# A change to a kernel

A Trainium2 kernel in raw Bass. Each change is traced through the code before it is run; then its result is given, and at the end why.

## The inputs

From the reference program:

~~~python
D_MODEL = 1024
BATCH = 1
SEQ = 512
DEPTH = 1
EPS = 1e-6
HG_HEADS = 8
HG_DK = 128
HG_DV = D_MODEL // HG_HEADS
HG_KW = HG_HEADS * HG_DK
HG_VW = HG_HEADS * HG_DV
HG_CHUNK = 32
CONV_WIDTH = D_MODEL
CONV_K = 31
IN_SIZES = (HG_KW, HG_KW, HG_VW, HG_VW, CONV_WIDTH, CONV_WIDTH, D_MODEL, D_MODEL)
IN_SPLITS = tuple(int(s) for s in np.cumsum(IN_SIZES)[:-1])
N_IN = sum(IN_SIZES)
PEER_HEADS = 8
PEER_NKEYS = 128
PEER_EXPERTS = PEER_NKEYS * PEER_NKEYS
PEER_DQ = 256
PEER_TOPK = 16
PEER_BLOCK = 128
DEPTH_2 = 2
N_MIXERS = 3
HEAD_DIM = 64
BLOCK = 128
D_FF = 4 * D_MODEL
A_HEADS = D_MODEL // HEAD_DIM
A_GROUPS = ((128, 1, 6), (512, 4, 5), (2048, 16, 5))
B_HEADS = D_MODEL // (2 * HEAD_DIM)
C_HEADS = D_MODEL // HEAD_DIM
C_KV_HEADS = 4
C_GROUP = C_HEADS // C_KV_HEADS
GRID_W = 64
ROPE_THETA = 10000.0
AXIS_ROPE_DIM = HEAD_DIM // 2
NUM_BUCKETS = 32
REL_MAX_DISTANCE = 1024
REL_BIAS_HEADS = A_HEADS
_drawn_inputs = setup_inputs
def setup_inputs(seed=0):
    out = dict(first_inputs(seed))
    for name, value in second_inputs(seed + 1).items():
        if name != "x":
            out[name + "_2"] = value
    return out
def setup_inputs(seed=0):
    import zlib
    import numpy as np
    out = dict(_drawn_inputs(seed))
    spreads = {}
    factors = {'ada_b': 2.876,
     'norm1_g': 6.731,
     'hg_norm_g': 8.0,
     'conv_b': 7.927,
     'conv_ln_g': 8.0,
     'conv_ln_b': 8.0,
     'norm2_g': 6.133,
     'norm_mix_g_2': 4.848,
     'norm_final_g_2': 8.237,
     'b_lambda_2': 4.903,
     'b_subln_g_2': 46.441,
     'norm_mlp_g_2': 3.424}
    for name, (base, spread) in spreads.items():
        noise = np.random.default_rng([zlib.crc32(name.encode()), seed]).standard_normal(out[name].shape)
        drawn = base * np.exp(spread * noise) if base else spread * noise
        out[name] = jnp.asarray(drawn.astype(out[name].dtype))
    for name, factor in factors.items():
        out[name] = (out[name] * factor).astype(out[name].dtype)
    return out
~~~

## The kernel

This version passes the check below. Parts that the changes do not touch are left out, as marked.

~~~python
import itertools
from contextlib import ExitStack, contextmanager
import numpy as np
import concourse.bass as bass
from concourse import mybir
from concourse.alu_op_type import AluOpType as ALU
P = 128
T = 512
D = 1024
KT = D // P
TT = T // P
EPS = 1e-6
HEADS = 8
CONV_K = 31
LEVELS = (64, 32, 16, 8, 4, 2, 1)
PEER_HEADS, NKEYS, TOPK = 8, 128, 16
SLOTS = PEER_HEADS * TOPK
A_HEADS = 16
A_GROUPS = ((128, 1, 6), (512, 4, 5), (2048, 16, 5))
B_HEADS = 8
GROUPS = 16
# ... lines 22 to 28 stand in the diff
LOWEST = -3.0e38
STRIP = T + (TT - 1) * P
RING = 4
BANKS = 4
Q_ADA1, Q_HEADS, Q_GATES, Q_WA, Q_WB, Q_WOUT, Q_WQ, Q_PEER = 0, 2, 6, 10, 11, 12, 13, 15
Q_QKV_A, Q_WO_A, Q_MLP_A = 47, 50, 51
Q_QKV_B, Q_WO_B, Q_MLP_B, Q_END = 59, 62, 63, 71
N_SPLIT = 8 * (Q_END - Q_HEADS)
# ... lines 37 to 50 left out
class Steps:
    def __init__(self, eng, sem):
        self.eng, self.sem, self.count, self.regs = eng, sem, 0, []
# ... lines 54 to 58 left out
    def mark(self, ins):
        ins.then_inc(self.sem, 1)
        self.count += 1
    def wait(self):
        self.eng.wait_ge(self.sem, self.value())
    def done(self, ins):
        self.mark(ins)
        self.wait()
# ... lines 67 to 73 left out
        at = self.count
# ... lines 75 to 80 left out
def build(nc, panels, xT, cols, consts, lmask, keysT, oh, rel, blam, ada_rest, u_rows, v_rows, outT, gdram, adram, btab, strips_dram):
    F32 = mybir.dt.float32
    U32 = mybir.dt.uint32
    ACT = mybir.ActivationFunctionType
    AX = mybir.AxisListType
    v_, s_, g_, t_ = nc.vector, nc.scalar, nc.gpsimd, nc.tensor
    ctx = ExitStack()
    with ctx:
# ... lines 89 to 91 left out
        def both(name, shape):
            with nc.sbuf_tensor(name, shape, F32) as t:
                pass
            return t, ctx.enter_context(nc.sbuf_tensor(name + "_r", shape, F32R))
        def sem(name):
            return ctx.enter_context(nc.semaphore(name))
        ps = ctx.enter_context(nc.psum_tensor("ps", [P, 8, 512], F32))
# ... lines 99 to 109 left out
        with nc.sbuf_tensor("arena", [P, 27520], F32) as arena:
# ... lines 111 to 120 left out
        ident, iota = cst[:, 0:P], cst[:, P:2 * P]
        def view(at, *shape):
            n = int(np.prod(shape))
            a = arena[:, at:at + n]
            if len(shape) == 1:
                return a
            names = "abcd"[:len(shape)]
            return a.rearrange("p (" + " ".join(names) + ") -> p " + " ".join(names),
                               **{names[k]: shape[k] for k in range(1, len(shape))})
        og, cv, sga, sgb = (view(4096 * n, KT, T) for n in range(4))
        og_r, cv_r, sga_r = parts[:3]
        at = 4096
# ... lines 133 to 164 left out
        qpeer = view(0, 16, T)
        gbuf = [view(16384, NKEYS, 64), view(8192, NKEYS, 64)]
        ky = view(8192, 16, P)
        srep = view(26624, P)
# ... lines 169 to 186 stand in the diff
        piu = sb("piu", [P, 2, SLOTS], U32)
        pif = piu[:].rearrange("p a b -> p (a b)").bitcast(F32).rearrange("p (a b) -> p a b", a=2)
        slot = sb("slot", [P, 3, SLOTS])
        slotT = sb("slotT", [P, 3, P])
# ... lines 191 to 194 left out
        act_in = view(16384, 4, DENSE)
        gi = view(17920, 2, 2 * DENSE_TILES, 512)
# ... lines 197 to 219 left out
        w_slot = [sem(f"w_slot{i}") for i in range(RING)]
        hi_ready, lo_ready = sem("hi_ready"), sem("lo_ready")
        gemm_done = sem("gemm_done")
        bank_free = [sem(f"bank_free{i}") for i in range(BANKS)]
# ... lines 224 to 242 left out
            "cv_ready", "mean_done", "xc_ready", "cvn_ready", "cvs_ready"))
        m_ready, lnsq_ready, upre = sem("m_ready"), sem("lnsq_ready"), sem("upre")
        x_high, warm, summed = sem("x_high"), sem("warm"), sem("summed")
        sc_done, sc_sb, ky_in = sem("sc_done"), sem("sc_sb"), sem("ky_in")
# ... lines 247 to 253 stand in the diff
        rows_in = [sem(f"rows_in{i}") for i in range(U_BUFS)]
        u_done, v_done = sem("u_done"), sem("v_done")
        gate_ps, gated_ps, hid_high = sem("gate_ps"), sem("gated_ps"), sem("hid_high")
        a_in = [sem(f"a_in{i}") for i in range(4)]
        vt_done, vt_sb = sem("vt_done"), sem("vt_sb")
        v_copied, v_turned = sem("v_copied"), sem("v_turned")
        g_in = [sem(f"g_in{i}") for i in range(2)]
# ... lines 261 to 263 left out
        for s in range(2):
            att.append({n: sem(f"{n}_{s}") for n in (
# ... lines 266 to 269 left out
        b_high, b_out = sem("b_high"), sem("b_out")
        bsq_ready = sem("bsq_ready")
        out_done, carried = sem("out_done"), sem("carried")
        def hot_at(n):
# ... lines 274 to 290 stand in the diff
            return cc[:, COLS[name] + k:COLS[name] + k + 1]
        @block.sync
        def _(sp):
            for j in range(RING):
                sp.dma_start(ring[:, j], panels[j]).then_inc(w_slot[j], 16)
# ... lines 296 to 314 stand in the diff
            sp.wait_ge(out_done, 64)
        @block.tensor
        def _(pe):
            not_split = [8 * Q_HEADS]
            def start_panel(q8, j, split, unit=8):
                if unit == 4:
                    pe.wait_ge(lo_ready, q8 * 4 + (j + 1 - not_split[0]))
                    pe.wait_ge(bank_free[j], q8 * 1 + 0)
# ... lines 323 to 325 left out
                else:
                    pe.wait_ge(w_slot[j % RING], q8 * 32 + 16 * (j // RING + 1))
                if not (isinstance(q8, int) and q8 * 2 + j // BANKS == 0):
                    pe.wait_ge(bank_free[j % BANKS], q8 * 2 + j // BANKS)
            def panel(q8, j, x, n=T, unit=8, ready=None, ks=range(KT)):
# ... lines 331 to 345 left out
                if ks[-1] == KT - 1:
                    last.then_inc(gemm_done, 1)
            def two_panels(q8, x, ready):
# ... lines 349 to 351 left out
                for k in range(KT):
                    pe.wait_ge(ready[0], ready[1] + k + 1)
                    for j in range(2):
# ... lines 355 to 357 left out
                        ins = t_.matmul(out, ring_r[:, j, k, :], xh[:, k, :], start=False, stop=(k == KT - 1))
                        if k == KT - 1:
                            ins.then_inc(gemm_done, 1)
# ... lines 361 to 393 left out
            for s in range(2):
                pe.wait_ge(gemm_done, 8 * s + 8)
# ... lines 396 to 478 left out
            def conv_mean(k):
                pe.wait_ge(cv_ready, k + 1)
                ins = t_.matmul(ps[:, 6, :], ones[:], cv[:, k, :], start=(k == 0), stop=(k == KT - 1))
# ... lines 482 to 540 left out
            for o in range(1, 4):
                first = 2 * Q_PEER + (FIRST + (HOT + BETWEEN) * (o - 1)) // 4
# ... lines 543 to 557 left out
            def up(q, r=None):
# ... lines 559 to 562 left out
            def down(s, q, par, g):
# ... lines 564 to 594 left out
            def attention(s, r, q_qkv, q_wo):
# ... lines 596 to 638 left out
                def weighted(n, par, hh, u, kt):
# ... lines 640 to 644 left out
                    ins = t_.matmul(ps[:, 6 + (hh if s == 0 else 0), :], vtok[:, kt, n * P:(n + 1) * P] if s else vs[:, par, kt, :],
# ... lines 646 to 727 left out
        def _(act):
# ... lines 729 to 734 left out
            def high(q8, j):
                if isinstance(q8, int) and 8 * q8 + j >= 8 * Q_END:
                    return
                act.wait_ge(w_slot[j % RING], q8 * 32 + 16 * (j // RING + 1))
                s_.activation(high_w[:, j % RING], ring[:, j % RING], ACT.Copy).then_inc(hi_ready, 1)
# ... lines 740 to 785 left out
            def high_x(r):
# ... lines 787 to 789 left out
                for k in range(KT):
                    act.wait_ge(upre, n + k + 1)
                    if r < 2:
                        ins = s_.activation(uT_r[:, k, :], sq[:, k, :], ACT.Identity, bias=ada[:, 24 * r + k:24 * r + k + 1])
                    else:
                        ins = s_.activation(uT_r[:, k, :], sq[:, k, :], ACT.Copy)
# ... lines 796 to 835 left out
            def head(h, hh, q8, ahead, before=True, last=False):
# ... lines 837 to 850 left out
                s_.activation(vb[:, hh], ps[:, 2, :].rearrange("p (a b) -> p a b", a=TT), ACT.Copy).then_inc(bank_free[2], 1)
# ... lines 852 to 903 left out
            def gates_pair(i):
                q8 = i + Q_GATES
                for par in range(2):
                    j0 = 4 * par
                    taken(q8, j0)
                    act.wait_ge(bank_free[1], q8 * 2 + par)
                    s_.activation(sg[:, 1, :], ps[:, 0, :], ACT.Sigmoid).then_inc(bank_free[0], 1)
# ... lines 911 to 920 left out
                    for j, dst in ((2, sga), (3, sgb)):
                        taken(q8, j0 + j)
                        to = dst[:, 2 * i + par:2 * i + par + 1, :] if isinstance(i, int) else dst[:, bass.ds(i * 2 + par, 1), :]
                        s_.activation(to, ps[:, j:j + 1, :], ACT.Sigmoid).then_inc(bank_free[j], 1)
# ... lines 925 to 960 left out
            def score_copy(hp):
                act.wait_ge(sc_done, hp + 1)
                s_.activation(qpeer[:, hp, :], ps[:, 4 + hp % 4, :], ACT.Copy).then_inc(sc_sb, 1)
            for j in range(16):
                taken(Q_WQ, j)
                s_.activation(qpeer[:, j, :], ps[:, j % BANKS, :], ACT.Copy).then_inc(bank_free[j % BANKS], 1)
                high(Q_WQ, j + 3)
                if j >= 2:
# ... lines 969 to 976 stand in the diff
                high(Q_PEER + n // 8, n % 8 + 3)
                act.wait_ge(bank_free[j], 2 * Q_PEER + n // 4 + 1)
                act.dma_start(adram[n:n + 1].rearrange("n p t -> p n t"), to.unsqueeze(1)).then_inc(a_out[j], 16)
            def gate_exps(o):
                act.wait_ge(gate_in, o + 1)
                s_.activation(slot[:, 2, :], slot[:, 2, :], ACT.Exp).then_inc(gate_exp, 1)
            def gates_out(o, n):
                half, t0 = n // 16, 4 * (n % 16)
                if n == 16 and o == 1:
# ... lines 986 to 1006 stand in the diff
                    act.wait_ge(g_in[g % 2], 16 * (g // 2 + 1))
                if m >= 2:
                    act.wait_ge(hid_ready[0], m - 1)
                s_.activation(ps[:, chain_bank(m), 0:DENSE].rearrange("p (a t) -> p a t", t=64), gi[:, g % 2, :, 64 * k:64 * k + 64],
                              ACT.Copy).then_inc(gate_ps, 1)
            def hid_top(m):
                act.wait_ge(gated_ps, m + 1)
                s_.activation(hid[1 - m // 8 % 2][0][:, m % 8, 0:DENSE], ps[:, chain_bank(m), 0:DENSE], ACT.Copy).then_inc(hid_high, 1)
# ... lines 1015 to 1021 stand in the diff
                if hots:
                    gates_out(o, at // 3 * 4 + at % 3)
                early(n)
                if hots and at % 3 == 2:
                    gates_out(o, at // 3 * 4 + 3)
                if n >= FIRST and HOT // 2 <= at < HOT // 2 + 8:
                    store_gates(o, 0, at - HOT // 2)
# ... lines 1029 to 1058 stand in the diff
                hid_top(m)
                if m + 4 < 8 * GROUPS:
                    fetch(m + 4)
                if s % 8 == 0 and s // 8 + 2 < GROUPS:
                    act.wait_ge(gate_ps, s + 8)
                    gates(s // 8 + 2)
                if m + 2 < 8 * GROUPS:
                    gate_copy(m + 2)
                taken(q + s // 8, s % 8)
                high(q + s // 8, s % 8 + 3)
                if s == 110:
                    act.wait_ge(v_done, SLOTS)
                    s_.activation(ysb, ps[:, 5:7, :].rearrange("p a b -> p (a b)"), ACT.Copy).then_inc(ysb_ready, 1)
            last_before(2, Q_PEER + 31)
            def up(s, q, g, par, first=False):
                for j in range(8):
# ... lines 1075 to 1079 left out
                    s_.activation(gel[:, j % 4, :], ps[:, j % BANKS, :], ACT.Relu).then_inc(bank_free[j % BANKS], 1)
                    high(q, j + 3)
            def down(q):
# ... lines 1083 to 1096 left out
            def attention(s, r, q_qkv):
# ... lines 1098 to 1171 left out
                for b in range(BANKS):
                    act.wait_ge(bank_free[b], 2 * (q_qkv + 3))
# ... lines 1174 to 1216 left out
        def _(ve):
# ... lines 1218 to 1329 left out
            for n in range(16):
# ... lines 1331 to 1333 left out
                if k == 0:
                    ins = v_.tensor_scalar(ada_front[:, s, :], rows, small[:, 0:1], None, ALU.mult)
                else:
                    ve.wait_ge(gemm_done, n)
                    ins = v_.scalar_tensor_tensor(out=ada_front[:, s, :], in0=rows, scalar=small[:, k:k + 1], in1=ada_front[:, s, :],
# ... lines 1339 to 1374 left out
            def ada_add(h, hh, n):
                ve.wait_ge(ada_in[n % 2], h * 32 + 16 * (n // 2 + 1))
                k = 4 * hh + n
                for half in range(2):
                    part = ada_in_buf[n % 2][:, 0, T * half:T * half + T]
                    if k == 0:
                        ins = v_.tensor_scalar(ada_sum[half], part, small[:, 0:1], None, ALU.mult)
                    else:
                        if half == 0:
                            ve.wait_ge(ada_used, h * 4 + n)
                        ins = v_.scalar_tensor_tensor(out=ada_sum[half], in0=part, scalar=small[:, k:k + 1], in1=ada_sum[half],
                                                      op0=ALU.mult, op1=ALU.add)
                ins.then_inc(ada_used, 1)
            def head(h, hh, q8, before=True, sets=None):
# ... lines 1389 to 1395 left out
                for n in range(TT):
                    ins = v_.tensor_tensor_scan(out=bb[:, n * P:(n + 1) * P], data0=ones[:], data1=lf[:, n * P:(n + 1) * P],
# ... lines 1398 to 1400 left out
                def differences(n):
                    l, r, m = seg(bb, LEVELS[n])
                    dl, dr, _ = seg(db[:, n % 2, :], LEVELS[n])
# ... lines 1404 to 1432 left out
                for n in range(7):
# ... lines 1434 to 1438 left out
                    dl, dr, _ = seg(db[:, n % 2, :], LEVELS[n])
                    ql, qr, _ = seg(q, LEVELS[n])
                    kl, kr, _ = seg(k, LEVELS[n])
                    xl, xr, _ = seg(sq[:, n, :], LEVELS[n])
# ... lines 1443 to 1462 left out
            def conv_pair(i):
                q8 = i + Q_GATES
                for par in range(2):
# ... lines 1466 to 1469 left out
                    v_.tensor_tensor(glu[:, PAD:PAD + T], ps[:, 1, :], sg[:, 1, :], ALU.mult).then_inc(bank_free[1], 1)
                    ve.wait_ge(bank_free[1], q8 * 2 + (par + 1))
# ... lines 1472 to 1491 left out
            def gated(j):
                taken(Q_WA, j)
                v_.tensor_tensor(sga[:, j, :], sga[:, j, :], ps[:, j % BANKS, :], ALU.mult).then_inc(bank_free[j % BANKS], 1)
# ... lines 1495 to 1514 left out
            for j in range(KT):
                taken(Q_WB, j)
                v_.tensor_tensor(sgb[:, j, :], sgb[:, j, :], ps[:, j % BANKS, :], ALU.mult).then_inc(bank_free[j % BANKS], 1)
                ve.wait_ge(bank_free[j % BANKS], 2 * Q_WB + j // BANKS + 1)
                S.done(v_.tensor_tensor(sga[:, j, :], sga[:, j, :], sgb[:, j, :], ALU.add))
                split_to(uT_r[:, j, :], sga_r[:, j, :], sga[:, j, :]).then_inc(m_ready, 1)
            def residual(q8, j, gain=None, n=T):
                taken(q8, j)
                if gain is not None:
                    ins = v_.scalar_tensor_tensor(out=hT[:, j, 0:n], in0=ps[:, j % BANKS, 0:n], scalar=ada[:, gain + j:gain + j + 1],
                                                  in1=hT[:, j, 0:n], op0=ALU.mult, op1=ALU.add)
                else:
                    ins = v_.tensor_tensor(hT[:, j, :], ps[:, j % BANKS, :], hT[:, j, :], ALU.add)
                ins.then_inc(bank_free[j % BANKS], 1)
# ... lines 1529 to 1531 left out
            def best(values_of, spare, vals, idx, first=False):
                S.done(v_.max(vals[:, 0:8], values_of))
                v_.max_index(idx[:, 0:8], vals[:, 0:8], values_of)
                S.done(v_.match_replace(spare, vals[:, 0:8], values_of, LOWEST))
                S.done(v_.max(vals[:, 8:16], spare))
                return v_.max_index(idx[:, 8:16], vals[:, 8:16], spare)
            h_tok = ps[:, 5:7, :].rearrange("p a b -> p (a b)")
            dots_done, sums_done = itertools.count(), itertools.count()
            def dot():
# ... lines 1541 to 1543 left out
                ve.wait_ge(rows_in[k % U_BUFS], 16 * (k // U_BUFS + 1))
                v_.tensor_tensor_reduce(out=u_buf[k % U_BUFS], in0=u_buf[k % U_BUFS], in1=h_tok, scale=1.0, scalar=0.0,
                                        op0=ALU.mult, op1=ALU.add, accum_out=act_s[:, k:k + 1]).then_inc(u_done, 1)
            def expert_sum():
                k = next(sums_done)
                ve.wait_ge(rows_in[k % V_BUFS], 16 * (len(range(k % V_BUFS, SLOTS, U_BUFS)) + k // V_BUFS + 1))
                if k == 0:
                    ins = v_.tensor_scalar(h_tok, v_buf[0], act_s[:, 0:1], None, ALU.mult)
                else:
                    ve.wait_ge(v_done, k)
# ... lines 1554 to 1571 stand in the diff
                for h in range(PEER_HEADS):
                    S.mark(best(cand[:, 256 * h:256 * h + 256], crep[:], tops[:, h, :], posu[:, h * TOPK:(h + 1) * TOPK]))
                    if h in dots_in_route.get(o, ()):
                        dot()
                S.wait()
                g3 = slot[:, 2, :].rearrange("p (h k) -> p h k", k=TOPK)
                v_.tensor_tensor(g3, tops[:], tops[:, :, 0:1].broadcast_to([P, PEER_HEADS, TOPK]), ALU.subtract).then_inc(gate_in, 1)
                S.mark(v_.tensor_scalar(piu[:, 0, :], posu[:], 4, None, ALU.logical_shift_right))
                S.done(v_.tensor_scalar(piu[:, 1, :], posu[:], 15, None, ALU.bitwise_and))
                S.done(v_.tensor_copy(pif, piu[:]))
                for s in range(2):
# ... lines 1583 to 1586 left out
                    S.done(v_.tensor_tensor(o4, o4, hix[:, :, s, :].unsqueeze(2).broadcast_to([P, PEER_HEADS, TOPK, TOPK]), ALU.mult))
# ... lines 1588 to 1593 left out
                S.done(v_.tensor_reduce(gsum[:, :, 0], g3, AX.X, ALU.add))
                S.done(v_.reciprocal(gsum[:, :, 1], gsum[:, :, 0]))
                to = gate_s.rearrange("p (h k) -> p h k", k=TOPK) if o == 0 else g3
                v_.tensor_tensor(to, g3, gsum[:, :, 1:2].broadcast_to([P, PEER_HEADS, TOPK]), ALU.mult).then_inc(slot_ready, 1)
# ... lines 1598 to 1604 stand in the diff
                    v_.tensor_tensor(is_b[:, four, :], iota.unsqueeze(1).broadcast_to([P, 4, P]),
                                     ps[:, 4, P + 4 * n:P + 4 * n + 4].unsqueeze(2).broadcast_to([P, 4, P]),
# ... lines 1607 to 1618 stand in the diff
                if o < 3:
# ... lines 1620 to 1628 stand in the diff
                v_.tensor_tensor(rest, ps[:, chain_bank(m), 0:DENSE], top, ALU.subtract).then_inc(hid_ready[0], 1)
            def tile(s, g, j, par):
                S.done(v_.tensor_tensor(gel[:, j % 4, :], gel[:, j % 4, :], rstd[:], ALU.mult))
                S.done(v_.tensor_tensor(gel[:, j % 4, :], gel[:, j % 4, :], gel[:, j % 4, :], ALU.mult))
                split_to(hid[par][0][:, j, :], hid[par][1][:, j, :], gel[:, j % 4, :]).then_inc(hid_ready[s], 1)
            def up(s, q, g, par):
# ... lines 1635 to 1637 left out
            def down(s, q, r=None):
                residuals(q, 40 if s == 0 else None, r)
            def hidden(s, q8, groups):
                up(s, q8, 0, 0)
                with S.loop(groups // 2 - 1, 48 if s else 32) as i:
                    up(s, i * 4 + (q8 + 1), i * 2 + 1, 1)
                    down(s, i * 4 + (q8 + 2))
                    up(s, i * 4 + (q8 + 3), i * 2 + 2, 0)
                    down(s, i * 4 + (q8 + 4))
                e = q8 + 2 * groups - 3
                up(s, e, groups - 1, 1)
                down(s, e + 1)
# ... lines 1650 to 1660 stand in the diff
            for s in range(8 * (GROUPS - 1)):
                gated_act(s + 8)
                for _ in range(sums_in_slot[s]):
                    expert_sum()
                hid_rest(s + 8)
                residual(q + s // 8, s % 8, 40, DENSE)
                if 116 <= s:
                    for k in (2 * (s - 116), 2 * (s - 116) + 1):
                        if k == 0:
                            ve.wait_ge(yt_ready, 1)
                        S.mark(v_.scalar_tensor_tensor(out=hT[:, k, DENSE:T], in0=ps[:, 5 + k // 4, (k % 4) * P:(k % 4 + 1) * P],
                                                       scalar=ada[:, 40 + k:41 + k], in1=hT[:, k, DENSE:T], op0=ALU.mult, op1=ALU.add))
            S.wait()
            down(0, q + GROUPS - 1, 3)
            norms_2_3()
            def attention(s, q_qkv):
# ... lines 1677 to 1679 left out
                for j in range(24):
                    taken(q_qkv, j)
                    bank = ps[:, j % BANKS, :]
                    if j < 8:
                        ins = v_.scalar_tensor_tensor(out=qT[:, j, :], in0=bank, scalar=-0.125, in1=rstd[:], op0=ALU.mult, op1=ALU.mult)
                    elif j < 16:
                        ins = v_.tensor_tensor(kT[:, j - 8, :], bank, rstd[:], ALU.mult)
                    else:
                        if j >= 18:
                            ve.wait_ge(vt_done, 8 * s + j - 17)
                        ins = v_.tensor_tensor(vf[:, j % 2, :], bank, rstd[:], ALU.mult)
                    ins.then_inc(bank_free[j % BANKS], 1)
                    if s == 0 and j == 7:
# ... lines 1693 to 1695 left out
                        S.wait()
# ... lines 1697 to 1735 left out
                def root_b(u):
# ... lines 1737 to 1745 left out
                    for step in range(3):
                        S.done(v_.tensor_tensor(t, y, y, ALU.mult))
                        S.done(v_.scalar_tensor_tensor(out=t, in0=t, scalar=-0.5, in1=x, op0=ALU.mult, op1=ALU.mult))
                        ins = v_.scalar_tensor_tensor(out=y, in0=t, scalar=1.5, in1=y, op0=ALU.add, op1=ALU.mult)
                        if step < 2:
                            S.done(ins)
                    ins.then_inc(rs_sqrt, 1)
# ... lines 1753 to 1773 left out
                if s == 0:
# ... lines 1775 to 1778 left out
                    S.wait()
# ... lines 1780 to 1794 left out
                    v_.tensor_tensor(wg[:], wg[:], gm[:, 2, :].unsqueeze(1).broadcast_to([P, 3, TT]), ALU.mult).then_inc(al_ready, 1)
# ... lines 1796 to 1833 left out
        def _(po):
            po.sem_inc(g_evac, 1)
            for s in (v_free, og_ready, gmm_done, att[0]["pt_ready"], att[1]["pt_ready"], att[0]["o_ready"]):
                po.sem_inc(s, 2)
            for s in bank_free:
                po.sem_inc(s, 4)
            for s in (f_ready, lvl_evac, o_copied, att[1]["o_ready"]):
                po.sem_inc(s, 1)
            def low(i, j):
                po.wait_ge(hi_ready, i * RING + (j + 1))
# ... lines 1844 to 1848 left out
            def first_attention():
                a = att[0]
                for b in range(BANKS):
                    po.wait_ge(bank_free[b], 2 * Q_WO_A)
                po.wait_ge(vt_sb, 8)
                stage_v(a, 0)
                po.wait_ge(lo_ready, 8 * (Q_WO_A - Q_HEADS) + RING - 1)
                stage_halves(a, 1)
                stage_v(a, 1)
                for n in range(6):
                    po.wait_ge(a["lg_done"], 8 * n + 8)
                    stage_halves(a, n + 2)
                    po.wait_ge(a["av_done"], 2 * n + 2)
                    stage_v(a, n + 2)
            def stage_halves(a, n):
# ... lines 1864 to 1866 left out
                def staged(ins):
                    ins.then_inc(a["staged"], 1)
                    po.wait_ge(a["staged"], done)
                if n:
                    po.wait_ge(a["v_staged"], n)
                for hh in range(2):
                    own, other = rows[hh], rows[1 - hh]
                    q2, k2, kl = (q0, q1)[hh], (k0, k1)[hh], (kl0, kl1)[hh]
                    if n < 3:
                        g_.tensor_tensor(kl[other, :], kT[other, n, :], kT[other, n, :], ALU.subtract).then_inc(a["zeroed"], 1)
                        po.wait_ge(a["zeroed"], 2 * n + hh + 1)
# ... lines 1878 to 1889 left out
            def low_b(a, u):
                po.wait_ge(b_high, u + 1)
# ... lines 1892 to 1897 left out
            for j in range(RING):
                low(at_gates, j)
            for k in range(KT):
                for j in range(RING):
                    if j == 2:
                        po.wait_ge(og_high, k + 1)
                        g_.tensor_tensor(og_r[:, k, :], og[:, k, :], sq_r[:, k, :], ALU.subtract).then_inc(og_low, 1)
                    low(at_gates + 1 + k, j)
            at_a = 8 * (Q_WO_A - Q_HEADS) // RING
            at_peer = 8 * (Q_PEER - Q_HEADS) // RING
            with po.Fori(0, at_peer - at_gates - KT - 1) as i:
# ... lines 1909 to 1914 stand in the diff
                                      in_offset=bass.IndirectOffsetOnAxis(ap=expert[:, k:k + 1], axis=0))\
                  .then_inc(rows_in[k % U_BUFS], 16)
            def gather_v(k):
                if k == 0:
                    po.wait_ge(u_done, SLOTS)
                    po.wait_ge(hot_ready, 5 * 32 * DENSE_TILES)
                if k == 2:
                    po.wait_ge(gmm_done, 32 * DENSE_TILES + 2)
                if k >= V_BUFS:
                    po.wait_ge(v_done, k - V_BUFS + 1)
# ... lines 1925 to 1935 stand in the diff
                        gather_u(k)
                for k in range(SLOTS):
                    if v_behind[k] == n:
                        gather_v(k)
            with po.Fori(0, at_a - at_peer - 16 * GROUPS // RING) as i:
                for j in range(RING):
                    low(i + (at_peer + 16 * GROUPS // RING), j)
            for j in range(RING - 1):
                low(at_a, j)
                if j == 0:
                    po.wait_ge(lo_ready, 8 * (Q_WO_A - Q_HEADS) + 1)
                    po.wait_ge(bank_free[0], 2 * Q_QKV_A + 3)
# ... lines 1948 to 1960 left out
def lay_out(inputs):
# ... lines 1962 to 1965 left out
    def hidden(up, down, groups):
        up = up.reshape(groups, 8, P, KT, P)
        out = [up[0]]
        for g in range(groups):
            if g + 1 < groups:
                out.append(up[g + 1])
            out.append(down[g])
        return out
    ada = np.asarray(f["ada_w"][0]).reshape(KT, P, 6, 1024).transpose(2, 0, 1, 3).reshape(48, P, 1024)
    z = pan(f["w_in"][0])[0].reshape(8, 8, P, KT, P)
    zq, zf, zi, zg, zca, zcb, zga, zgb = z
    seq = [np.concatenate([ada[8:16], ada[0:8]]).reshape(16, P, KT, P)]
    seq.append(np.stack([zf, zq, zi, zg], 1).reshape(32, P, KT, P))
    seq.append(np.stack([zcb, zca, zga, zgb], 1).reshape(32, P, KT, P))
# ... lines 1980 to 1986 stand in the diff
    panels = np.concatenate(seq, 0)
    assert panels.shape[0] == 8 * Q_END
    def c(a):
        return np.asarray(a).reshape(-1, P).T
    conv = f["conv_w"][0].reshape(CONV_K, KT, P).transpose(2, 1, 0).reshape(P, KT * CONV_K)
    cols = np.concatenate([
# ... lines 1993 to 1997 left out
    s_, t_ = np.arange(P)[:, None], np.arange(P)[None, :]
# ... lines 1999 to 2021 left out
def kernel(**inputs):
# ... lines 2023 to 2031 left out
    gdram = nc.dram_tensor("gdram", [DENSE_TILES, 2, P, NKEYS, 64], F32, kind="Internal").ap()
    btab = nc.dram_tensor("btab", [2, A_HEADS, 1024], F32, kind="Internal").ap()
    strips_dram = nc.dram_tensor("strips_dram", [2 * A_HEADS, P, STRIP], F32, kind="Internal").ap()
    adram = nc.dram_tensor("adram", [8 * GROUPS, P, DENSE], F32, kind="Internal").ap()
# ... lines 2036 to 2039 left out
~~~

## The check

Each version is built for the chip and then run in the instruction-level simulator with its race detector on. The run must end, and the outputs must be finite and agree with the reference within bounds. A version can fail by a data race, a semaphore race, a deadlock, NaN or inf, wrong values, a read of memory that it has not written, or a refusal by the build. The simulator fills memory that was never written with NaN and refuses most reads of bytes that still belong to an earlier tile.

## Change 1, to the kernel above

~~~diff
--- before.py
+++ after.py
@@ -22,7 +22,7 @@
 DENSE = T - P
 DENSE_TILES = DENSE // P
 ORDER = (3, 0, 1, 2)
-FIRST, HOT, BETWEEN = 24, 24, 12
+FIRST, HOT, BETWEEN = 28, 24, 8
 U_BUFS, V_BUFS = 5, 4
 LAMBDA_INIT = 0.8 - 0.6 * float(np.exp(-0.3))
 NEG = -1.0e30
@@ -169,18 +169,20 @@
         st_f = st[:].rearrange("p a b -> p (a b)")
         is_b = st_f[:, 0:8 * P].rearrange("p (a c) -> p a c", c=P)
         gated_a = st_f[:, 8 * P:16 * P].rearrange("p (a c) -> p a c", c=P)
-        ranked = view(24576, TT, 16, TOPK)
-        ranked_at = arena[:, 25600:26624].bitcast(U32).rearrange("p (t a b) -> p t a b", t=TT, b=TOPK)
+        ranked = view(16384, TT, 16, TOPK)
+        ranked_at = arena[:, 17408:18432].bitcast(U32).rearrange("p (t a b) -> p t a b", t=TT, b=TOPK)
         sc4, ix4 = view(0, TT, 16, TOPK), view(1024, TT, 16, TOPK)
+        ix_s = view(18432, 16, TOPK)
         cand = view(24576, 2048)
         oneh = cand
-        slot_a = cand[:, 0:P]
+        slot_a, gate_c = cand[:, 0:P], cand[:, P:2 * P]
         u_buf = [view(2048 + D * n, D) for n in range(U_BUFS)]
         v_buf = [view(24576, D), view(25600, D), st_f[:, 0:D], st_f[:, D:2 * D]]
         expert = arena[:, 26752:26880].bitcast(U32)
         gate_s, act_s = view(26880, SLOTS), view(27008, SLOTS)
         ysb = view(24576, D)
         gel_first = [view(10240 + DENSE * j, DENSE) for j in range(4)]
+        gel_kept = [view(2048 + DENSE * j, DENSE) for j in range(8)]
         gel_then = [view(7168, DENSE), view(7552, DENSE), act_out[:, 0, 0:DENSE], view(27136, DENSE)]
         tops = sb("tops", [P, PEER_HEADS, TOPK])
         posu = sb("posu", [P, SLOTS], U32)
@@ -247,7 +249,8 @@
         gate_in, gate_exp, slot_ready, slot_tr = (sem(n) for n in (
             "gate_in", "gate_exp", "slot_ready", "slot_tr"))
         hot_ready, gmm_done, g_evac = (sem(n) for n in ("hot_ready", "gmm_done", "g_evac"))
-        g_first, g_out, g_last = ([sem(f"{n}{i}") for i in range(c)] for n, c in (("g_first", 2), ("g_out", 2), ("g_last", 4)))
+        g_out, g_last = ([sem(f"{n}{i}") for i in range(c)] for n, c in (("g_out", 2), ("g_last", 4)))
+        all_ranked = sem("all_ranked")
         a_out = [sem(f"a_out{i}") for i in range(4)]
         expert_ready, h_token, act_ready, ysb_ready, yt_ready = (sem(n) for n in (
             "expert_ready", "h_token", "act_ready", "ysb_ready", "yt_ready"))
@@ -274,17 +277,19 @@
             return FIRST + (HOT + BETWEEN) * (n // 32) + (n % 32) * HOT // 32
         def shared(total, parts, n):
             return (n + 1) * total // parts - n * total // parts
-        dots_in_route = {1: (3, 4, 5, 6, 7), 2: (1, 3, 5, 7), 3: (1, 3, 5, 7)}
-        dots_hot = {1: 38, 2: 38, 3: 39}
-        dot_at, sum_at = [], []
+        LATE = 14
+        dots_in_route = {1: (0, 2, 4, 6)}
+        dots_hot = {1: 41, 2: 41, 3: 42}
+        dot_at = [FIRST - 10 + h for h in dots_in_route[1]]
         for o in range(1, 4):
-            start = FIRST + (HOT + BETWEEN) * (o - 1)
-            dot_at += [start - (9 if o == 1 else 12) + h for h in dots_in_route[o]]
             dot_at += [hot_at(32 * (o - 1) + n) for n in range(32) for _ in range(shared(dots_hot[o], 32, n))]
         sums_in_slot = [shared(SLOTS - 8, 108, s) if s < 108 else 0 for s in range(8 * GROUPS)]
-        sum_at = [-3] * 4 + [-1] * 4 + [s for s in range(8 * GROUPS) for _ in range(sums_in_slot[s])]
+        sum_at = [-8, -7, -6, -5, -4, -3, -2, -1] + [s for s in range(8 * GROUPS) for _ in range(sums_in_slot[s])]
         assert len(dot_at) == len(sum_at) == SLOTS
         block = ctx.enter_context(nc.Block())
+        def gates_of(n):
+            first = 512 * ((n + GROUPS - 1) % GROUPS)
+            return gdram.rearrange("a h j i t -> j (a h) (i t)")[:, :, first:first + 512]
         def chain_bank(n):
             return 4 if n % 2 == 0 else 7
         def col(name, k=0):
@@ -296,19 +301,22 @@
             def load(i, j):
                 sp.wait_ge(gemm_done, i * RING + (j + 1))
                 sp.dma_start(ring[:, j], panels[i * RING + (RING + j)]).then_inc(w_slot[j], 16)
-            up_loads = 8 * (Q_PEER + GROUPS) // RING - 1
+            up_loads = 8 * (Q_PEER + GROUPS) // RING - 2
+            def first_gates(n):
+                sp.wait_ge(g_last[3 - 3 * n], 32)
+                sp.dma_start(gi[:, n], gates_of(n)).then_inc(g_in[n], 16)
             with sp.Fori(0, up_loads) as i:
                 for j in range(RING):
                     load(i, j)
-            for h in range(2):
-                sp.wait_ge(g_first[h], 16 * (DENSE_TILES - h))
-            sp.wait_ge(g_out[0], 112 * DENSE_TILES)
-            sp.wait_ge(g_last[0], 32)
-            for g in range(2):
-                sp.dma_start(gi[:, g], gdram.rearrange("a h j i t -> j (a h) (i t)")[:, :, 512 * g:512 * g + 512]).then_inc(g_in[g], 16)
-            with sp.Fori(0, 8 * Q_END // RING - 1 - up_loads) as i:
+            sp.wait_ge(g_out[0], 128 * DENSE_TILES)
+            sp.wait_ge(g_out[1], 128 * (DENSE_TILES - 1))
+            first_gates(0)
+            for j in range(RING):
+                load(up_loads, j)
+            first_gates(1)
+            with sp.Fori(0, 8 * Q_END // RING - 2 - up_loads) as i:
                 for j in range(RING):
-                    load(i + up_loads, j)
+                    load(i + (up_loads + 1), j)
             for n in range(4):
                 sp.wait_ge(u_ready, 50 + 2 * n)
                 sp.dma_start(outT[:, 2 * n:2 * n + 2], sq[:, 2 * n:2 * n + 2]).then_inc(out_done, 16)
@@ -969,8 +977,12 @@
                     score_copy(j - 2)
             def early(n):
                 j = n % BANKS
+                act.wait_ge(gemm_done, 8 * Q_PEER + n + 1)
+                if n >= 8 * (GROUPS - 1):
+                    s_.activation(gel_kept[n % 8], ps[:, j, 0:DENSE], ACT.Gelu).then_inc(bank_free[j], 1)
+                    high(Q_PEER + n // 8, n % 8 + 3)
+                    return
                 to = (gel_first if n < FIRST else gel_then)[j]
-                act.wait_ge(gemm_done, 8 * Q_PEER + n + 1)
                 if n >= 4:
                     act.wait_ge(a_out[j], 16 * (n // 4))
                 s_.activation(to, ps[:, j, 0:DENSE], ACT.Gelu).then_inc(bank_free[j], 1)
@@ -986,21 +998,19 @@
                     for j in range(4):
                         act.wait_ge(a_out[j], 16 * (FIRST // 4))
                 if n % 16 == 0 and o > 1:
-                    act.wait_ge(g_first[half], 16 * (o - 1))
-                    act.wait_ge(g_out[half], 112 * (o - 1))
+                    act.wait_ge(g_out[half], 128 * (o - 1))
                 act.wait_ge(gmm_done, 32 * (o - 1) + n + 3)
                 s_.activation(gbuf[half][:, :, t0:t0 + 4].rearrange("p i t -> p t i"),
                               ps[:, 7, :].rearrange("p (a b) -> p a b", a=4), ACT.Copy).then_inc(g_evac, 1)
             def store_gates(o, half, piece):
                 act.wait_ge(g_evac, 32 * (o - 1) + 16 * half + 17)
-                done = g_last[piece % 4] if (o, half) == (3, 1) else g_out[half] if piece else g_first[half]
+                done = g_last[piece % 4] if (o, half) == (3, 1) else g_out[half]
                 rows = slice(16 * piece, 16 * piece + 16)
                 act.dma_start(gdram[o - 1, half, :, rows, :], gbuf[half][:, rows, :]).then_inc(done, 16)
             def gates(g):
-                act.dma_start(gi[:, g % 2], gdram.rearrange("a h j i t -> j (a h) (i t)")[:, :, 512 * g:512 * g + 512])\
-                   .then_inc(g_in[g % 2], 16)
+                act.dma_start(gi[:, g % 2], gates_of(g)).then_inc(g_in[g % 2], 16)
             def fetch(m):
-                act.dma_start(act_in[:, m % 4:m % 4 + 1, :], adram[m:m + 1].rearrange("n p t -> p n t")).then_inc(a_in[m % 4], 16)
+                act.dma_start(act_in[:, m % 4:m % 4 + 1, :], adram[m - 8:m - 7].rearrange("n p t -> p n t")).then_inc(a_in[m % 4], 16)
             def gate_copy(m):
                 g, k = m // 8, m % 8
                 if k == 0:
@@ -1015,7 +1025,7 @@
             early(0)
             score_copy(14)
             score_copy(15)
-            exps_behind = {8: 0, 20: 1, FIRST + HOT + 6: 2, FIRST + 2 * HOT + BETWEEN + 6: 3}
+            exps_behind = {5: 0, 22: 1, FIRST + HOT + 4: 2, FIRST + 2 * HOT + BETWEEN + 4: 3}
             for n in range(1, 8 * GROUPS):
                 o, at = (n - FIRST) // (HOT + BETWEEN) + 1, (n - FIRST) % (HOT + BETWEEN)
                 hots = n >= FIRST and at < HOT
@@ -1029,30 +1039,32 @@
                 if n >= FIRST and o < 3 and HOT <= at < HOT + 8:
                     store_gates(o, 1, at - HOT)
                 if o == 3 and at == HOT - 1:
-                    for piece in (0, 4, 1, 5, 2, 6, 3, 7):
+                    for piece in (7, 3, 0, 4, 1, 5, 2, 6):
                         store_gates(o, 1, piece)
                 if n in exps_behind:
                     gate_exps(exps_behind[n])
-                if n == 8 * GROUPS - 7:
+                if n == 8 * GROUPS - 9:
                     act.wait_ge(u_done, SLOTS)
                     s_.activation(act_s[:], act_s[:], ACT.Gelu).then_inc(act_ready, 1)
-                    act.wait_ge(g_first[0], 16 * DENSE_TILES)
-                    act.wait_ge(g_out[0], 112 * DENSE_TILES)
-                    for m in range(4):
+                if n == 8 * GROUPS - 4:
+                    act.wait_ge(g_out[0], 128 * DENSE_TILES)
+                    for j in range(4):
+                        act.wait_ge(a_out[j], 16 * (2 * GROUPS - 2))
+                    for m in range(8, 12):
                         fetch(m)
                 if n == 8 * GROUPS - 2:
                     act.wait_ge(hot_ready, 5 * 32 * DENSE_TILES)
                     for m in range(2):
                         gate_copy(m)
-            for j in range(4):
-                act.wait_ge(a_out[j], 16 * 2 * GROUPS)
-            for m in range(8):
-                if m % 2 == 0:
-                    act.wait_ge(g_last[m // 2], 32)
+                    for q in range(4):
+                        act.wait_ge(g_last[q], 32)
+                    for m in range(4):
+                        hid_top(m)
+                        gate_copy(m + 2)
+            for m in range(4, 8):
                 hid_top(m)
-                fetch(m + 4)
                 gate_copy(m + 2)
-            act.wait_ge(g_out[1], 112 * (DENSE_TILES - 1))
+            act.wait_ge(g_out[1], 128 * (DENSE_TILES - 1))
             q = Q_PEER + GROUPS
             for s in range(8 * (GROUPS - 1)):
                 m = s + 8
@@ -1554,18 +1566,22 @@
                     ins = v_.scalar_tensor_tensor(out=h_tok, in0=v_buf[k % V_BUFS], scalar=act_s[:, k:k + 1], in1=h_tok,
                                                   op0=ALU.mult, op1=ALU.add)
                 ins.then_inc(v_done, 1)
+            def rank(tt, hp):
+                return best(qpeer[:, hp, tt * P:(tt + 1) * P], srep[:], ranked[:, tt, hp, :], ranked_at[:, tt, hp, :])
+            others = [(tt, hp) for hp in range(16) for tt in ORDER[1:]]
+            at_once = len(others) - LATE
             for hp in range(16):
                 ve.wait_ge(sc_sb, hp + 1)
-                for tt in ORDER:
-                    ins = best(qpeer[:, hp, tt * P:(tt + 1) * P], srep[:], ranked[:, tt, hp, :], ranked_at[:, tt, hp, :])
+                ins = rank(ORDER[0], hp)
+                for n in range(hp * at_once // 16, (hp + 1) * at_once // 16):
+                    ins = rank(*others[n])
             S.done(ins)
-            S.mark(v_.tensor_copy(sc4, ranked))
-            S.done(v_.tensor_copy(ix4, ranked_at))
+            S.done(v_.tensor_copy(ix_s, ranked_at[:, ORDER[0]]))
             def route(o, tt):
                 if o >= 2:
                     ve.wait_ge(hot_ready, 5 * 32 * (o - 1))
-                hsc = sc4[:, tt].rearrange("p (h s) k -> p h s k", s=2)
-                hix = ix4[:, tt].rearrange("p (h s) k -> p h s k", s=2)
+                hsc = (sc4 if o else ranked)[:, tt].rearrange("p (h s) k -> p h s k", s=2)
+                hix = (ix4[:, tt] if o else ix_s).rearrange("p (h s) k -> p h s k", s=2)
                 S.done(v_.tensor_tensor(cand.rearrange("p (h i j) -> p h i j", h=PEER_HEADS, i=TOPK),
                                         hsc[:, :, 0, :].unsqueeze(3).broadcast_to([P, PEER_HEADS, TOPK, TOPK]),
                                         hsc[:, :, 1, :].unsqueeze(2).broadcast_to([P, PEER_HEADS, TOPK, TOPK]), ALU.add))
@@ -1598,7 +1614,8 @@
                 ve.wait_ge(slot_ready, 3 * o + 3)
             def one_hots(o):
                 ve.wait_ge(slot_tr, o)
-                S.done(v_.tensor_copy(slot_a, ps[:, 4, 0:P]))
+                S.mark(v_.tensor_copy(slot_a, ps[:, 4, 0:P]))
+                S.done(v_.tensor_copy(gate_c, ps[:, 4, 2 * P:3 * P]))
                 for n in range(32):
                     ve.wait_ge(gmm_done, 32 * (o - 1) + n + 1)
                     four = slice(4 * (n % 2), 4 * (n % 2) + 4)
@@ -1607,12 +1624,18 @@
                                      ALU.is_equal).then_inc(hot_ready, 1)
                     for k in range(4):
                         now = 4 * n + k
-                        v_.scalar_tensor_tensor(out=gated_a[:, 4 * (n % 2) + k], in0=iota, scalar=slot_a[:, now:now + 1],
-                                                in1=ps[:, 4, 2 * P + now:2 * P + now + 1].broadcast_to([P, P]),
-                                                op0=ALU.is_equal, op1=ALU.mult).then_inc(hot_ready, 1)
+                        v_.tensor_scalar(gated_a[:, 4 * (n % 2) + k], iota, slot_a[:, now:now + 1], gate_c[:, now:now + 1],
+                                         ALU.is_equal, ALU.mult).then_inc(hot_ready, 1)
                     for _ in range(shared(dots_hot[o], 32, n)):
                         dot()
             route(0, ORDER[0])
+            for n in range(at_once, len(others)):
+                ins = rank(*others[n])
+            S.done(ins)
+            S.mark(v_.tensor_copy(sc4, ranked))
+            v_.tensor_copy(ix4, ranked_at).then_inc(all_ranked, 1)
+            ve.wait_ge(all_ranked, 1)
+            S.wait()
             route(1, ORDER[1])
             for o in range(1, 4):
                 one_hots(o)
@@ -1620,9 +1643,12 @@
                     route(o + 1, ORDER[o + 1])
             def gated_act(m):
                 ve.wait_ge(gate_ps, m + 1)
-                ve.wait_ge(a_in[m % 4], 16 * (m // 4 + 1))
+                if m < 8:
+                    ve.wait_ge(bank_free[m % BANKS], 2 * (Q_PEER + GROUPS) - 1 + m // BANKS)
+                else:
+                    ve.wait_ge(a_in[m % 4], 16 * (m // 4 - 1))
                 chain = ps[:, chain_bank(m), 0:DENSE]
-                v_.tensor_tensor(chain, act_in[:, m % 4, :], chain, ALU.mult).then_inc(gated_ps, 1)
+                v_.tensor_tensor(chain, gel_kept[m] if m < 8 else act_in[:, m % 4, :], chain, ALU.mult).then_inc(gated_ps, 1)
             def hid_rest(m):
                 ve.wait_ge(hid_high, m + 1)
                 top, rest = (part[:, m % 8, 0:DENSE] for part in hid[1 - m // 8 % 2])
@@ -1650,11 +1676,11 @@
                 down(s, e + 2, 5 if s == 1 else 7)
             ve.wait_ge(act_ready, 1)
             S.done(v_.tensor_tensor(act_s[:], act_s[:], gate_s[:], ALU.mult))
-            for _ in range(4):
+            for _ in range(6):
                 expert_sum()
             for m in range(8):
                 gated_act(m)
-                if m % 2:
+                if m in (1, 3):
                     expert_sum()
                 hid_rest(m)
             q = Q_PEER + GROUPS
@@ -1909,6 +1935,8 @@
                 for j in range(RING):
                     low(i + (at_gates + KT + 1), j)
             def gather_u(k):
+                if k == 3:
+                    po.wait_ge(all_ranked, 1)
                 if k >= U_BUFS:
                     po.wait_ge(u_done, k - U_BUFS + 1)
                 g_.indirect_dma_start(out=u_buf[k % U_BUFS], out_offset=None, in_=u_rows,
@@ -1925,11 +1953,11 @@
                 g_.indirect_dma_start(out=v_buf[k % V_BUFS], out_offset=None, in_=v_rows,
                                       in_offset=bass.IndirectOffsetOnAxis(ap=expert[:, k:k + 1], axis=0))\
                   .then_inc(rows_in[k % V_BUFS], 16)
-            u_behind = [14] * U_BUFS + [at + 4 for at in dot_at[:SLOTS - U_BUFS]]
-            v_behind = [8 * GROUPS - 6 + k for k in range(V_BUFS)] + [8 * GROUPS + at + 3 for at in sum_at[:SLOTS - V_BUFS]]
+            u_behind = [13, 14, 15, 20, 21] + [at + 3 for at in dot_at[:SLOTS - U_BUFS]]
+            v_behind = [8 * GROUPS - 9 + k for k in range(V_BUFS)] + [8 * GROUPS + at + 3 for at in sum_at[:SLOTS - V_BUFS]]
             for n in range(16 * GROUPS):
                 low(at_peer + n // RING, n % RING)
-                if n == 14:
+                if n == 13:
                     po.wait_ge(expert_ready, 1)
                 for k in range(SLOTS):
                     if u_behind[k] == n:
@@ -1980,7 +2008,7 @@
     seq += [pan(f["w_a"][0])[0], pan(f["w_b"][0])[0], pan(f["w_out"][0])[0], pan(f["peer_wq"][0])[0]]
     up = f["peer_u"][0].reshape(NKEYS, P, KT, P).transpose(0, 3, 2, 1)
     up, down = (w.reshape(16, 8, P, KT, P) for w in (up, pan(f["peer_v"][0])))
-    seq += [*up, *down]
+    seq += [*up, *np.roll(down, 1, 0)]
     for s, (qkv, wo) in enumerate((("a_w_qkv_2", "a_w_o_2"), ("b_w_qkv_2", "b_w_o_2"))):
         seq += [pan(f[qkv][0])[0], pan(f[wo][0])[0]]
         seq += hidden(pan(f["mlp_w_in_2"][s])[0], pan(f["mlp_w_out_2"][s]), 4)
~~~

### Trace

1. Hunks in order.
 - FIRST 28, BETWEEN 8.
 - `ranked`/`ranked_at` move to 16384..18432; new `ix_s` 18432..18688, `gate_c`, `gel_kept` 2048..5120.
 - `g_first` folds into `g_out`; new `all_ranked`.
 - Dot and sum tables, `gates_of`, SP loads with `first_gates`.
 - `early`, store and fetch waits, and the act tail.
 - Vector ranking split, `one_hots` operands, `gated_act`, sum counts.
 - Pool gather waits and slots; `np.roll` of the down panels.

2. Table sizes. Dots: 4 + 41 + 41 + 42 = 128. Sums: 8 + 120 = 128. Tiles start at 28, 60 and 92, multiples of 4, so `first` on PE is exact. Half-1 stores use at 24..31, exactly the 32-slot period. The last hot slot is 92 + 23 = 115.

3. Are any scores ranked before they exist? `at_once` = 34. hp=0 ranks others 0,1 (hp 0); hp=1 ranks 2,3 (hp 0,1); hp=15 ranks 31..33 (hp 10,11). Index n has hp n//3, never above the hp waited for. Late items 34..47 are hp 11..15, words 5632..8192.

4. Does a gather destroy late scores? `u_buf[0..2]` is 2048..5120, hp 4..9, finished at the first `S.done(ins)`, which precedes `expert_ready`. `u_buf[3]` is 5120..6144 and touches hp 11, but `if k == 3: po.wait_ge(all_ranked, 1)` covers it. `sc4`/`ix4` overwrite 0..2048 after the late ranks' `S.done`. `gel_then` at 7168 touches hp 14; its first write is at n=28, after act's `gate_exps(1)` at n=22, whose `gate_in` 2 follows `all_ranked`.

5. Route 0 reads `ranked[:, 3]` and `ix_s`, both written and waited for. `cand` no longer aliases `ranked`, so the other tiles' entries ranked before route 0 survive. The declaration of `crep` is left out, so its address cannot be checked against 5632..8192. `gbuf[0]` overlays `ranked`: its first write waits on `gmm_done`, which needs `hot_ready` from `one_hots(1)`, behind `all_ranked` and `S.wait()`.

6. `one_hots`: `gate_c` is 24704..24832, copied from bank 4 under `S.done`, with the mark for `slot_a` before it. `tensor_scalar` gives (iota == a) * gate, two fp32 [P,1] scalars of one dtype, as the Trainium skill's VectorE page requires. `hot_ready` stays at 5 per step. The next route waits 5*32*(o-1) before it rewrites `cand`.

7. Early dots: route 1 runs dots 0..3 at h 0,2,4,6. Gathers 0..2 are at pool slots 13..15, 3 at 20, 4 at 21. Act blocks at n=22 having raised panels through 25, so the pool can reach them. Gather 5 at 21 waits for `u_done` 1, supplied by dot 0. The middle: dot 9 at hot step 4 (slot 31) needs gather 9 at pool slot 31, which needs high panel 31, made in act slot 28. The last gathers fall near slot 116, before act waits for `u_done` 128 at 119.

8. Gate stores: eight pieces of 16 make 128 per half and tile, and each reuse waits for the full cumulative total. In the last half, each `g_last` gets two pieces, 32. `gates_of(0)` takes i 120..127, in piece 7, hence `g_last[3]`; `gates_of(1)` takes i 0..7, piece 0, hence `g_last[0]`. SP also waits 384 and 256 on `g_out`. Later groups are read by act after all four `g_last` and `g_out[1]` 256.

9. SP counts: the first loop leaves panels through local 123 loaded. `first_gates(0)` needs only act slot 115, so panels 124..127 are not needed for it. Then one row of loads, then `2*Q_END - 2 - up_loads` rows from `up_loads + 1`. The last row index is 2*Q_END - 2 and loads the last panel. No row is missed.

10. `gel_kept`: panels 120..127 are written after slot 119's `u_done` 128, so `u_buf[0..2]` is free. The reader waits `2*(Q_PEER+GROUPS)-1+m//4`; evacuation of panel 120+m brings the bank count to 2*(Q_PEER+15)+m//4+1, the same number. Is `gel_kept` overwritten by hidden tiles? The hidden layout is left out. The old `g_last[m//2]` waits match pieces m//2 and 4+m//2 of `gbuf[1]`, so hidden group 0 fits 8192..16384. The next hidden group starts with `hid_top(8)`, after `gated_ps` 9, when all eight kept tiles have been consumed. Even an overlay of 2048..5120 by it is ordered.

11. `adram`: only n < 120 is stored, 30 per semaphore; act waits 480 before fetching `adram[0..3]` for m=8..11. Reader m=8 waits 16, m=12 waits 32. `act_in` overlays `gbuf[0]`, with `g_out[0]` 384 waited. Rolled down panels put group 15 first, matching kept panels, `m - 8`, and (n+15)%16 for gates.

12. Can act block at n=126? `hid_top(0)` needs vector past six sums. Gathers 4,5 are at pool slots 123,124 with `v_done` 1,2. Sum 6 needs gather 6 at 125, sum 7 gather 7 at 126; high panel 126 was made at act slot 123. `gated_act(3)` needs panel 123, evacuated. `gate_copy(5)` needs `hid_ready` 4, after sum 7. Act then reaches early(127), and vector's m=4..7 wait only on act's `gate_copy` and `hid_top` and on panels 124..127. Gathers 8..11 need `v_done` 5..8, all supplied. No cycle.

13. Chain banks: `gate_copy` into 4 and 7 comes after `hot_ready` 480, and act itself evacuated the last gate product from bank 7. `gate_c` and `slot_a` under `v_buf[0]` are protected by the same 480 in `gather_v(0)`.

14. Weighing: no printed line gives a fault. The riskiest new access is the gather into `u_buf` while late scores are still live; the split at k == 3 with `all_ranked` closes it. The second is `gel_kept`, closed by the `u_done` and `bank_free` waits. The residual risk lies in unprinted PE placement and the address of `crep`. The forecast is a pass.

Verdict before the run: it passes the check (chance of passing: 79 in 100).

### Result

The version deadlocked.

~~~text
DeadlockException: Deadlock detected!
simulate(): machine quiescent with 9 timeline(s) still parked — deadlock:
  The program has branches, so an instruction said to be still to come may never run.
  Core 0: ACT is stuck at I-15095 (Activation, kernel.py:1003): gmm_done (Sem172) is 98 and must be >= 99. Everything found on this core that adds to it has run; PE I-5269 (Matmult, kernel.py:546) is the last in program order.
  Core 0: PE is stuck at I-5368 (EventSemaphore, just before kernel.py:349): lo_ready (Sem105) is 231 and must be >= 232. PL I-25766 (TensorTensor, kernel.py:1870) would add 1, but PL is stuck at it; 148 more instructions would add to it.
  Core 0: DVE is stuck at I-21650 (EventSemaphore, just before kernel.py:1651): gate_ps (Sem197) is 0 and must be >= 1. ACT I-15125 (Activation, kernel.py:1020) would add 1, but comes 17 instructions after I-15095, where ACT is stuck; 127 more instructions would add to it.
  Core 0: SP is stuck at I-26848 (FusedRegOps, just before kernel.py:303): gemm_done (Sem106) is 247 and must be >= 248. PE I-5308 (Matmult, kernel.py:351) adds 1 on each pass of its loop, and PE is stuck in that loop at I-5368; 243 more instructions would add to it.
  Core 0: PL is stuck at I-25766 (TensorTensor, kernel.py:1870): hi_ready (Sem104) is 231 and must be >= 23
~~~

## Trying a fix

ACT is stuck in `gates_out`, where `gmm_done` is 98 and must be 99. The wait is for `32 * (o - 1) + n + 3`. Three tiles reach at most 64 + 31 + 3 = 98, so 99 means `o` = 4, `n` = 0. `FIRST, HOT, BETWEEN = 28, 24, 8` sets this off: the period falls from 36 to 32, and a fourth window opens at 28 + 96 = 124 instead of 132, past the loop. `hots` is bounded only from below. ACT therefore stops before `early(124)`, whose `high` would split panel 127. That starves PL, then PE (`lo_ready` 231 of 232) and SP (`gemm_done` 247 of 248); DVE waits for `gate_copy`. PL's line is cut after "must be >= 23". A repair must end `hots` after tile 3. Restoring the constants would undo the change. The fourth window holds only `at` 0 to 3, so no printed `store_gates` condition fires in it.

~~~diff
--- before.py
+++ after.py
@@ -1029,5 +1029,5 @@
             for n in range(1, 8 * GROUPS):
                 o, at = (n - FIRST) // (HOT + BETWEEN) + 1, (n - FIRST) % (HOT + BETWEEN)
-                hots = n >= FIRST and at < HOT
+                hots = n >= FIRST and o < 4 and at < HOT
                 if hots:
                     gates_out(o, at // 3 * 4 + at % 3)
~~~

Slots 124 to 127 now run no `gates_out`, so `early(124)` splits panel 127 and the parked engines go on. Windows 28, 60 and 92 keep all 96 evacuations. The new risk is the tail that the deadlock hid: the fetches at 124, the four `hid_top` calls at 126, `gel_kept` and the rolled panels. Their printed counts agree: 480 on `a_out`, gathers 6 and 7 by slot 126. Unprinted PE lines and the hidden layout remain, so a pass is likely but not sure. Chance of passing: 82 in 100.

The patched version passed the check.

The run confirms that ending `hots` after tile 3 removes the deadlock, and that the tail behind it passes in the simulator; the patched version was not run on a chip. The patch cures the fault and adds no wait. It gives up no part of the change. The half-0 `store_gates` condition, `if n >= FIRST and HOT // 2 <= at < HOT // 2 + 8:`, has no upper bound on `o` either. With `FIRST` at 28 and `HOT` at 24 it would need one if the period fell to 29 or less, since `at` = 12 of the fourth window would then come by n = 127.

## Why change 1 failed

The rule is the code's own arithmetic: a wait cannot ask for more than its producers ever add. Pool's opening `po.sem_inc(s, 2)` gives the offset, and PE's `for o in range(1, 4)` ends the products after three tiles. Before the change only the longer period kept the act loop inside that range. A chip would hang too: the Trainium skill's page "Debugging Trainium Hangs" lists unsatisfiable semaphore waits as a cause (not run).

The trace in hindsight. Step 2 went wrong: "The last hot slot is 92 + 23 = 115." It enumerated the three intended tiles and never evaluated `o` and `at` over `range(1, 8 * GROUPS)`. The last trip gives n = 127, `o` = 4, `at` = 3, so `hots` is true there. The change leaves that condition untouched and moves the constants under it.

Step 12 asked whether ACT can block at n = 126 but took arrival there for granted. Its gather slots and `v_done` counts do recount correctly, and the patched version got through that stretch. Step 8's store counts hold as well, since no store condition fires for `o` = 4. Step 14's "no printed line gives a fault" is false: the `hots` line, the `gates_out` wait and the loop's range are all printed.

To carry over. When a change retunes the start or period of a schedule decoded by division and remainder, evaluate the decoded index at the loop's last trip, and compare each wait that index forms with the total its producers ever add.
